# A change to a kernel

A Trainium2 kernel in Tile. Each change is traced through the code before it is run; then its result is given, and at the end why.

## The inputs

From the reference program:

~~~python
D_MODEL = 1024
BATCH = 1
SEQ = 2048
DEPTH = 1
DEC_BATCH = 8
DEC_SEQ = 4
PAST_LEN = 16384
PAGE_SIZE = 128
N_BRANCH = 4
BRANCH_W = D_MODEL // 2
CONV_W = 4
EPS = 1e-6
SSD_HEADDIM = 64
SSD_HEADS = BRANCH_W // SSD_HEADDIM
SSD_GROUPS = 2
SSD_RPG = SSD_HEADS // SSD_GROUPS
SSD_STATE = 64
SSD_CONV_CH = BRANCH_W + 2 * SSD_GROUPS * SSD_STATE
SSD_CHUNK = 128
S5_GROUP = 16
S5_GROUPS = BRANCH_W // S5_GROUP
S5_STATE = 64
ML_HEADS = 4
ML_HEADDIM = BRANCH_W // ML_HEADS
ML_CHUNK = 128
HG_HEADS = 4
HG_HEADDIM = BRANCH_W // HG_HEADS
HG_CHUNK = 64
IN_SPLITS = (BRANCH_W, SSD_CONV_CH, SSD_HEADS,
             BRANCH_W, BRANCH_W,
             BRANCH_W, BRANCH_W, BRANCH_W, ML_HEADS, ML_HEADS,
             BRANCH_W, BRANCH_W, BRANCH_W, BRANCH_W,
             N_BRANCH * D_MODEL)
D_IN = sum(IN_SPLITS)
kernel_name = "hybrid_ssd_s5_mlstm_hgrn2_decode_step"
F32 = jnp.float32
_first_inputs = setup_inputs
_narrow_inputs = setup_inputs
~~~

The reference program's inputs, by name, type and shape:

~~~text
x_prompt: float32 [1, 2048, 1024]
x_sample: float32 [8, 4, 1024]
state_ssd_conv: float32 [1, 8, 3, 768]
state_ssd: float32 [1, 8, 8, 64, 64]
state_s5_re: float32 [1, 8, 32, 64]
state_s5_im: float32 [1, 8, 32, 64]
state_mlstm_conv: float32 [1, 8, 3, 512]
state_mlstm_C: float32 [1, 8, 4, 128, 128]
state_mlstm_n: float32 [1, 8, 4, 128]
state_mlstm_m: float32 [1, 8, 4]
state_hgrn: float32 [1, 8, 4, 128, 128]
norm_w: float32 [1, 1024]
w_in: float32 [1, 1024, 10000]
ssd_conv_w: float32 [1, 4, 768]
ssd_conv_b: float32 [1, 768]
ssd_dt_bias: float32 [1, 8]
ssd_A_log: float32 [1, 8]
ssd_D: float32 [1, 8]
ssd_norm_w: float32 [1, 512]
s5_A_re: float32 [1, 32, 64]
s5_A_im: float32 [1, 32, 64]
s5_B_re: float32 [1, 32, 64, 16]
s5_B_im: float32 [1, 32, 64, 16]
s5_C_re: float32 [1, 32, 16, 64]
s5_C_im: float32 [1, 32, 16, 64]
s5_D: float32 [1, 512]
s5_log_dt: float32 [1, 32]
s5_glu_w: float32 [1, 512, 512]
ml_conv_w: float32 [1, 4, 512]
ml_conv_b: float32 [1, 512]
ml_wq: float32 [1, 4, 128, 128]
ml_wk: float32 [1, 4, 128, 128]
ml_wv: float32 [1, 4, 128, 128]
ml_i_bias: float32 [1, 4]
ml_f_bias: float32 [1, 4]
ml_norm_w: float32 [1, 512]
ml_skip: float32 [1, 512]
hg_lb_logits: float32 [1, 512]
hg_norm_w: float32 [1, 512]
w_branch: float32 [1, 4, 512, 1024]
w_out: float32 [1, 1024, 1024]
final_norm_w: float32 [1024]
~~~

## The kernel

This version passes the check below. Parts that the changes do not touch are left out, as marked.

~~~python
import math
from contextlib import ExitStack
import numpy as np
import concourse.bass as bass
import concourse.tile as tile
from concourse import mybir
F = mybir.dt.float32
FR = mybir.dt.float32r
BF = mybir.dt.bfloat16
I32 = mybir.dt.int32
AF = mybir.ActivationFunctionType
OP = mybir.AluOpType
AX = mybir.AxisListType
PSUM = bass.MemoryType.PSUM
P = 128
NTOK = 2048
NS = 32
NB = 4
TB = 512
TX = TB + NS
# ... lines 21 to 23 left out
WIDX = dict(xbc=0, u=6, gate=10, cx=14, cz=18, co=22, df=26, di=30, dq=34, dg=38, merge=42)
# ... lines 25 to 30 left out
class K:
# ... lines 32 to 45 left out
        self.tm = self.pool("tm", 1)
        self.cm = self.pool("cm", 1)
        self.mp = self.pool("mp", 1)
        self.sp = self.pool("sp", 1)
# ... lines 50 to 56 left out
        self.dq = getattr(nc, DQ)
# ... lines 58 to 61 left out
        self.tri = c[:, CO["tri"]:CO["tri"] + P]
        self.tris = c[0:NS, CO["tris"]:CO["tris"] + NS]
# ... lines 64 to 83 left out
        for _ in range(3):
# ... lines 85 to 88 left out
    def role(self, tag, name):
        return self.mp.tile([P, 645], F, tag="r" + tag, name=name, bufs=ROLES[tag])
    def psum(self, shape, name, dense=False):
        pool = self.pp if dense else self.pm
        t = pool.tile([P, 512], F, tag="pj" if dense else "mx", name=name)
        return t
# ... lines 95 to 125 left out
    def proj_tm(self, nb, src, evac, name, width=256):
# ... lines 127 to 133 left out
    def token_major(self, nb, w, xhi, xlo, name, width, ks=(0, 4, 8)):
# ... lines 135 to 151 left out
            xt = self.tm.tile([P, 1280], F, tag="tm", name=f"xt{nb}_{c}", bufs=TMB)[:, :1024]
# ... lines 153 to 162 left out
                xt = self.tm.tile([P, 1280], F, tag="tm", name=f"xt0_{c}", bufs=TMB)[:, :1024]
# ... lines 164 to 190 left out
    def load_x(self, nb):
        nc = self.nc
        rs = self.xrs
        rb = self.cm.tile([P, TX], F, tag="cm", name=f"rb{nb}", bufs=CMB)
# ... lines 195 to 200 left out
        for k in range(KT):
            xr = self.cm.tile([P, TX], F, tag="t2", name=f"xr{nb}_{k}", bufs=T2B)[:, :TB]
# ... lines 203 to 211 left out
    def small_gates(self, nb):
        nc = self.nc
        ncc = 5 if nb == 0 else 4
        G = self.G
        gt = self.cm.tile([P, TX], F, tag="t2", name=f"gt{nb}", bufs=T2B)
        e, z, z2 = [gt[:, 80 * u:80 * u + 80].rearrange("p (c n) -> p c n", n=16) for u in range(3)]
        fl = lambda t: t[:, :ncc].rearrange("p c n -> p (c n)")
        g2, e2, zz, zz2 = fl(G), fl(e), fl(z), fl(z2)
        nc.vector.scalar_tensor_tensor(e2, g2, -1.0, g2, op0=OP.mult, op1=OP.min)
        nc.scalar.activation(e2, e2, AF.Exp)
# ... lines 222 to 229 left out
        self.dt = self.sp.tile([P, 5, 8], F, tag="dt", name=f"dt{nb}", bufs=2)
# ... lines 231 to 256 left out
    def gates(self, nb, i, first, last):
        nc = self.nc
        if last:
            self.mhi = [self.cm.tile([P, TX], F, tag="cm", name=f"mhi{nb}_{m}", bufs=CMB).bitcast(FR) for m in range(8)]
            self.mlo = [self.role(t, f"mlo{nb}_{m}")[:, :TX].bitcast(FR)
                        for m, t in enumerate("aabcdeff")]
        wb = None
        for m in range(8):
# ... lines 265 to 270 left out
            for (o, n) in self.slices(nb):
                a = self.acc[m][:, o:o + n]
                if not first:
                    th = self.cm.tile([P, TX], F, tag="t2", name=f"gth_{nb}_{i}_{m}_{o}", bufs=T2B)[:, :n]
# ... lines 275 to 286 left out
                if last:
                    mh = self.mhi[m][:, o:o + n]
                    nc.scalar.mul(mh, a, 0.5)
# ... lines 290 to 292 left out
    def out(self, nb):
# ... lines 294 to 296 left out
        ss = self.sp.tile([P, 4, 5], F, tag="oss", name=f"oss{nb}", bufs=1)
# ... lines 298 to 302 left out
        for nq in range(4):
            r = self.tm.tile([P, 5, 256], F, tag="tm", name=f"res{nb}_{nq}", bufs=TMB)
            cs = slice(nq * 256, (nq + 1) * 256)
            if end and nq % 2 == 0:
                fnw = self.cm.tile([P, TX], F, tag="cm", name=f"fnw{nb}_{nq}", bufs=CMB)[:, :512]
                nc.sync.dma_start(fnw, self.i["fnw"][nq * 256:nq * 256 + 512].partition_broadcast(P))
            nc.sync.dma_start(r[:, 0:4], self.i["x"][nb * TB:(nb + 1) * TB, cs].rearrange("(c p) n -> p c n", p=P))
            if nb == 0:
                nc.sync.dma_start(r[:NS, 4], self.i["x"][NTOK:NTOK + NS, cs])
# ... lines 312 to 328 left out
        v = self.sp.tile([P, 5], F, tag="ov", name=f"ov{nb}", bufs=1)
        v2 = self.sp.tile([P, 5], F, tag="ov2", name=f"ov2{nb}", bufs=1)
# ... lines 331 to 336 left out
        nc.sync.dma_start(fnw, self.i["fnw"].partition_broadcast(P))
        for nq in range(4):
            cs = slice(nq * 256, (nq + 1) * 256)
            for (c, o, m) in ch:
                nc.vector.scalar_tensor_tensor(res[nq][:m, c], res[nq][:m, c], rs[:m, c:c + 1], fnw[:m, cs],
                                               op0=OP.mult, op1=OP.mult)
            nc.sync.dma_start(self.o["y"][nb * TB:(nb + 1) * TB, cs].rearrange("(c p) n -> p c n", p=P), res[nq][:, 0:4])
            if nb == 0:
                nc.sync.dma_start(self.o["y"][NTOK:NTOK + NS, cs], res[nq][:NS, 4])
    def out_end(self, nb, nq, c, m, ss, res, fw):
# ... lines 347 to 352 left out
        elif nq == 3 and c in (1, 3, 4):
            lo = c - 1 if c < 4 else 4
            v = self.sp.tile([P, 5], F, tag="ov", name=f"ov{nb}_{c}", bufs=1)[:, :c + 1 - lo]
# ... lines 356 to 359 left out
            for u in (0, 1, 3, 2):
                r = res[u]
                for d in range(lo, c + 1):
                    a, b = r[:m, d], rs[:, d - lo:d - lo + 1]
                    if u in (1, 2):
                        nc.scalar.mul(a, a, b)
# ... lines 366 to 378 left out
    def conv_tile(self, nb, widx, halo, hin, hout, w, b, name, dst=None):
        nc = self.nc
        raw = self.cm.tile([P, RW], F, tag="raw", name=f"raw_{name}_{nb}", bufs=2)
# ... lines 382 to 394 left out
        acc = self.cm.tile([P, TX], F, tag="cm", name=f"cv_{name}_{nb}", bufs=CMB)
# ... lines 396 to 404 left out
        th = self.cm.tile([P, TX], F, tag="t2", name=f"th_{name}_{nb}", bufs=T2B)
        nc.scalar.activation(th[:, :T], acc[:, :T], AF.Tanh, scale=0.5)
        if dst is None:
            dst = [(acc[:, :T], slice(0, P))]
# ... lines 409 to 411 left out
    def ssd_setup(self):
# ... lines 413 to 417 left out
        self.ssd_h = cp.tile([P, 256], F, name="ssd_h")
        nc.vector.memset(self.ssd_h, 0.0)
        self.negA = cp.tile([P, 8], F, name="negA")
        nc.scalar.activation(self.negA, self.rv[:, 16:24], AF.Exp)
# ... lines 422 to 424 left out
    def ssd_inproj(self, nb):
# ... lines 426 to 428 left out
        for j in range(6):
            dst = None
            if j == 5:
                self.CTm = [self.cm.tile([P, TX], F, tag="cm", name=f"CT{nb}_{g}", bufs=CMB) for g in range(2)]
                dst = []
                for g in range(2):
                    nc.gpsimd.memset(self.CTm[g][64 - 64 * g:128 - 64 * g, :T], 0.0)
                    dst.append((self.CTm[g][64 * g:64 * g + 64, :T], slice(64 * g, 64 * g + 64)))
# ... lines 437 to 440 left out
    def ssd_z(self, nb):
        nc = self.nc
        self.zs = []
        self.G = G = self.sp.tile([P, 5, 16], F, tag="G", name=f"G{nb}", bufs=2)
        if nb == 0:
            nc.vector.memset(G, 0.0)
        for q in range(2):
            zt = self.tm.tile([P, 5, 256], F, tag="tm", name=f"zs{nb}_{q}", bufs=TMB)
            def evac(ps, c, m, zt=zt, b=slice(8 * q, 8 * q + 8)):
                nc.scalar.activation(zt[:m, c], ps[:, :256], AF.Tanh, scale=0.5)
                nc.vector.scalar_tensor_tensor(zt[:m, c], zt[:m, c], 1.0, ps[:, :256], op0=OP.add, op1=OP.mult)
                nc.vector.tensor_tensor(G[:m, c, b], ps[:, 256:264], self.rv[:m, b], op=OP.add)
            self.proj_tm(nb, self.i["wz"][2 * q:2 * q + 2], evac, f"z{q}", 264)
            self.zs.append(zt)
            yield
        self.small_gates(nb)
        yield
    def ssd_core(self, nb, c, m):
# ... lines 459 to 473 stand in the diff
            nc.tensor.matmul(pc[:, g, :m], BT, CT[g], start=True, stop=True)
        nc.tensor.transpose(pc[:, 2], BT, self.ident)
        Bt = self.mp.tile([P, P], F, tag="ssdB", name=f"Bt{nm}", bufs=2)[:m]
        nc.scalar.copy(Bt, pc[:, 2])
        px = self.psum(None, f"px{nm}")[:m]
# ... lines 479 to 500 stand in the diff
        y = self.role("d", f"y{nm}")[:m, :512]
        hv = lambda t: t.rearrange("p (h d) -> p h d", h=8)
        nc.vector.tensor_tensor(hv(y), hv(yo), self.ea[:m, c].unsqueeze(2).to_broadcast([m, 8, 64]), op=OP.mult)
        nc.vector.tensor_tensor(y, y, yi, op=OP.add)
        nc.gpsimd.tensor_tensor(y, xs, y, op=OP.add)
        for q in range(2):
            qs = slice(q * 256, (q + 1) * 256)
            nc.gpsimd.tensor_tensor(self.zs[q][:m, c], y[:, qs], self.zs[q][:m, c], op=OP.mult)
            nc.scalar.activation(xs[:, qs], self.zs[q][:m, c], AF.Square, accum_out=self.yss[:m, q, c:c + 1])
    def ssd_mix(self, nb):
        nc = self.nc
        ncc = 5 if nb == 0 else 4
        self.a_all = self.sp.tile([P, 5, 8], F, tag="a_all", name=f"a_all{nb}", bufs=1)
        self.dtq = self.sp.tile([P, 5, 8], F, tag="dtq", name=f"dtq{nb}", bufs=1)
        nc.vector.tensor_tensor(self.a_all[:, :ncc], self.dt[:, :ncc],
                                self.negA.unsqueeze(1).to_broadcast([P, ncc, 8]), op=OP.mult)
        nc.vector.tensor_scalar(self.dtq[:, :ncc], self.dt[:, :ncc], 0.125, None, op0=OP.mult)
        fl = lambda t: t.rearrange("p c h -> p (c h)")
        self.ea = self.sp.tile([P, 5, 8], F, tag="ea", name=f"ea{nb}", bufs=1)
        self.nac = self.sp.tile([P, 5, 8], F, tag="nac", name=f"nac{nb}", bufs=1)
        dec = self.sp.tile([P, 4, 4], F, tag="dec", name=f"dec{nb}", bufs=1)
        self.arow = [self.dp.tile([32, P], F, tag="arow", name=f"arow{nb}", bufs=2)]
        rows = self.cm.tile([P, TX], F, tag="t2", name=f"ssdr{nb}", bufs=T2B)
        pe = self.psum(None, f"pea{nb}")
        nc.tensor.matmul(pe[:, 0:32], self.tri, fl(self.a_all[:, 0:4]), start=True, stop=True)
        nc.tensor.matmul(pe[:, 32:64], self.ones, fl(self.a_all[:, 0:4]), start=True, stop=True)
        nc.scalar.activation(fl(self.ea[:, 0:4]), pe[:, 0:32], AF.Exp)
        for g in range(2):
# ... lines 529 to 534 stand in the diff
        if nb == 0:
            self.arow.append(self.dp.tile([8, NS], F, name="arows"))
            nc.tensor.matmul(pe[:NS, 64:72], self.tris, self.a_all[:NS, 4], start=True, stop=True)
            nc.scalar.activation(self.ea[:NS, 4], pe[:NS, 64:72], AF.Exp)
            nc.vector.tensor_scalar(self.nac[:NS, 4], pe[:NS, 64:72], -1.0, None, op0=OP.mult)
            nc.tensor.transpose(pe[:8, 256:256 + NS], self.nac[:NS, 4], self.ident[:NS, :NS])
            nc.scalar.mul(rows[:8, P:P + NS], pe[:8, 256:256 + NS], -1.0)
            self.dq.dma_start(self.arow[1], rows[:8, P:P + NS])
        self.yss = self.sp.tile([P, 2, 5], F, tag="yss", name=f"yss{nb}", bufs=1)
# ... lines 544 to 562 stand in the diff
        v = self.sp.tile([P, 5], F, tag="yv", name=f"yv{nb}", bufs=1)
        nc.vector.tensor_tensor(v[:, :ncc], self.yss[:, 0, :ncc], self.yss[:, 1, :ncc], op=OP.add)
        nc.vector.tensor_scalar(v[:, :ncc], v[:, :ncc], 1.0 / 512, 4 * EPS, op0=OP.mult, op1=OP.add)
        rs = self.rsqrt(v[:, :ncc], "yr")
        for (c, o, m) in self.chunks(nb):
            for q in range(2):
                nc.scalar.mul(self.zs[q][:m, c], self.zs[q][:m, c], rs[:m, c:c + 1])
        for j in range(4):
            yt = self.zs[j // 2][:, :, (j % 2) * P:(j % 2 + 1) * P]
            hi, lo = self.new_y(nb, 0, j)
            pt = self.psum(None, f"ypt{nb}_{j}")
            for c in range(4):
                nc.tensor.transpose(pt[:, c * P:(c + 1) * P], yt[:, c], self.ident)
            self.split(hi[:, :TB], lo[:, :TB], pt, self.cvec("snw", j))
            if nb == 0:
                pt = self.psum(None, f"ypts{nb}_{j}")
                nc.tensor.transpose(pt[:, :NS], yt[:NS, 4], self.ident[:NS, :NS])
# ... lines 580 to 585 left out
            self.split(hi[:, :T], lo[:, :T], t[:, :T], scale)
    def split(self, hi, lo, src, scale):
        nc = self.nc
        nc.scalar.mul(hi, src, scale)
        nc.vector.scalar_tensor_tensor(lo, src, scale, hi.bitcast(F), op0=OP.mult, op1=OP.subtract)
    def ssd_sample(self, nb):
        nc = self.nc
        a = self.a_all[:NS, 4]
        hh = [self.yp.tile([P, TX], F, tag="yh" if u < 2 else "yl", name=f"ssd_h0{u}", bufs=YB)[:, :512]
              .rearrange("p (b n) -> p b n", b=2) for u in range(4)]
        for u in range(4):
            nc.sync.dma_start(hh[u], self.i["ssd"][:, 2 * u:2 * u + 2])
            nc.gpsimd.tensor_scalar(hh[u], hh[u], 0.5, None, op0=OP.mult)
        tmp = self.cm.tile([P, TX], F, tag="t2", name="ssd_tmp", bufs=T2B)
        am = tmp[:NS, 0:64].rearrange("p (b h) -> p b h", b=8)
        nc.vector.tensor_tensor(am, a.unsqueeze(1).to_broadcast([NS, 8, 8]),
                                self.msb.unsqueeze(2).to_broadcast([NS, 8, 8]), op=OP.mult)
# ... lines 603 to 615 stand in the diff
        Bm = []
        for u in range(2):
            Bm.append(self.role("f", f"Bm{u}")[:NS, :512].rearrange("p (h t) -> p h t", h=4))
            nc.vector.tensor_tensor(Bm[u], Bt.unsqueeze(1).to_broadcast([NS, 4, P]),
                                    self.msb[:, 4 * u:4 * u + 4].unsqueeze(2).to_broadcast([NS, 4, P]), op=OP.mult)
        yo = self.psum(None, "yos")[:NS]
        for g in range(2):
            gs = slice(g * 64, (g + 1) * 64)
            cs = slice(g * 256, (g + 1) * 256)
            for b in range(8):
                nc.tensor.matmul(yo[:, cs], Cm[:, g, b], hh[b // 2][:, b % 2], start=(b == 0), stop=(b == 7))
        self.ssd_y(nb, 4, NS, yi, yo, xs)
        for b in range(8):
            hv = hh[b // 2][:, b % 2].rearrange("p (r d) -> p r d", r=4)
            nc.vector.tensor_tensor(hv, hv, dec[:, b].unsqueeze(2).to_broadcast([P, 4, 64]), op=OP.mult)
        for b2 in range(4):
            st = self.psum(None, f"sts{b2}").rearrange("p (b n) -> p b n", b=2)
            for b in range(2):
                for g in range(2):
                    gs = slice(g * 64, (g + 1) * 64)
                    nc.tensor.matmul(st[gs, b], Bm[b2 // 2][:, (b2 % 2) * 2 + b, gs], xde[:, g * 256:(g + 1) * 256],
                                     start=True, stop=True)
            nc.vector.tensor_tensor(hh[b2], hh[b2], st, op=OP.add)
# ... lines 639 to 641 left out
    def ssd_final(self):
        nc = self.nc
        h = self.role("b", "ssdhf")[:, :256]
        nc.vector.tensor_scalar(h, self.ssd_h, 2.0, None, op0=OP.mult)
        nc.sync.dma_start(self.o["p_ssd"], h)
        nc.sync.dma_start(self.o["p_ssd_conv"], self.ssd_halo)
    def hg_setup(self):
        nc, cp = self.nc, self.cp
        self.S = [cp.tile([P, P], F, name=f"hgS{h}") for h in range(4)]
        for h in range(4):
            nc.gpsimd.memset(self.S[h], 0.0)
# ... lines 653 to 656 left out
        nc.scalar.activation(e, e, AF.Exp)
# ... lines 658 to 668 left out
    def silu2(self, nb, widx, name):
        nc = self.nc
        t = self.cm.tile([P, TX], F, tag="cm", name=f"{name}_{nb}", bufs=CMB)
# ... lines 672 to 676 left out
    def tm_copy(self, nb, widx, name):
        t = self.tm.tile([P, 5, 256], F, tag="tm", name=f"{name}_{nb}", bufs=TMB)
        self.proj_tm(nb, self.i["win"][widx:widx + 2], lambda ps, c, m: self.nc.scalar.copy(t[:m, c], ps), name)
        return t
    def hg_head(self, nb, h):
        nc = self.nc
        if h % 2 == 0:
            self.hv = self.tm_copy(nb, WIDX["di"] + h, f"hv{h}")
            yield
        v = self.hv[:, :, (h % 2) * P:(h % 2 + 1) * P]
        T = TX if nb == 0 else TB
        nm = f"{nb}_{h}"
        f = self.cm.tile([P, TX], F, tag="cm", name=f"hf{nm}", bufs=CMB)
        k0 = self.cm.tile([P, TX], F, tag="cm", name=f"hk0{nm}", bufs=CMB)
        def evac(ps, o, n):
            th = self.cm.tile([P, TX], F, tag="t2", name=f"hth{nm}_{o}", bufs=T2B)[:, :n]
# ... lines 693 to 698 left out
        q = self.silu2(nb, WIDX["dq"] + h, f"hq{h}")
        qC = self.cm.tile([P, TX], F, tag="cm", name=f"hqc{nm}", bufs=CMB)
        nc.vector.tensor_tensor(qC[:, :T], q[:, :T], f[:, :T], op=OP.mult)
        X1 = self.role(HXR, f"hx{nm}")
        kR = self.cm.tile([P, TX], F, tag="cm", name=f"hk{nm}", bufs=CMB)
# ... lines 704 to 710 left out
        Cn = self.role("c", f"hC{nm}")
# ... lines 712 to 714 left out
        gs = self.silu2(nb, WIDX["dg"] + h, f"hgs{h}")
        yield
        c4 = lambda t: t[:, :512].rearrange("p (c t) -> p c t", c=4)
        att = c4(self.role("a", f"hatt{nm}"))
        atts = None
        if nb == 0:
            atts = self.sp.tile([NS, NS], F, tag="atts", name=f"hatts{h}", bufs=2)
        pa = self.psum(None, f"hpa{nm}_d")
        for c in range(4):
            cs = slice(c * P, (c + 1) * P)
            nc.tensor.matmul(pa[:, cs], k0[:, cs], q[:, cs], start=True, stop=True)
        mk = self.cst[:, CO["lvl"]:CO["lvl"] + P]
        nc.vector.tensor_tensor(att, c4(pa), mk.unsqueeze(1).to_broadcast([P, 4, P]), op=OP.mult)
# ... lines 728 to 731 left out
        for l in range(1, 7):
            m = 1 << l
            pa = self.psum(None, f"hpa{nm}_{l}")
            if l == 1:
                for c in range(4):
                    cs = slice(c * P, (c + 1) * P)
                    nc.tensor.matmul(pa[:, cs], kR[:, cs], X1[:, cs], start=True, stop=True)
# ... lines 739 to 743 left out
                for (at, ps, w) in todo:
# ... lines 745 to 752 left out
                    bc = lambda t: t.unsqueeze(1).to_broadcast([w, n4[0], n4[1], 2])
                    nc.vector.copy_predicated(av[:, :, :, 1::2], bc(mkd), pv[:, :, :, 0:2])
                    nc.vector.copy_predicated(av[:, :, :, 2:4], bc(mku), pv[:, :, :, 2:4])
            elif m <= 16:
# ... lines 757 to 764 left out
                nc.vector.copy_predicated(av, mk.rearrange("p (b m) -> p b m", m=m).unsqueeze(1)
# ... lines 766 to 793 left out
        krt = c4(self.role("b", f"hkrt{nm}"))
# ... lines 795 to 797 left out
        S = self.S[h]
        for c in range(4):
            nc.tensor.matmul(pd[:, c], krt[:, c], v[:, c], start=True, stop=True)
        for c in range(4):
            nc.tensor.matmul(po[:, c], att[:, c], v[:, c], start=True, stop=False)
            nc.tensor.matmul(po[:, c], qC[:, c * P:(c + 1) * P], S, start=False, stop=True)
            nc.vector.scalar_tensor_tensor(S, S, C[:, co + c:co + c + 1], pd[:, c], op0=OP.mult, op1=OP.add)
        ncc = 5 if nb == 0 else 4
        on = self.role("e", f"hon{nm}").rearrange("p (c t) -> p c t", c=5)[:, :, 0:P]
        ss = self.sp.tile([P, 5], F, tag="hss", name=f"hss{nm}", bufs=2)
# ... lines 808 to 814 left out
        vv = self.sp.tile([P, 5], F, tag="hvv", name=f"hvv{nm}", bufs=2)
        nc.vector.tensor_scalar(vv[:, :ncc], ss[:, :ncc], 1.0 / P, EPS * 4 * P, op0=OP.mult, op1=OP.add)
        rs = self.rsqrt(vv[:, :ncc], "hr")
        nc.vector.tensor_tensor(on[:, 0:4], po, rs[:, 0:4].unsqueeze(2).to_broadcast([P, 4, P]), op=OP.mult)
# ... lines 819 to 822 left out
        nc.vector.scalar_tensor_tensor(gs[:, :TB], pt, nw, gs[:, :TB], op0=OP.mult, op1=OP.mult)
        if nb == 0:
            nc.scalar.mul(on[:NS, 4], pos, rs[:NS, 4:5])
            pt = self.psum(None, f"hpts{nm}")
            nc.tensor.transpose(pt[:, :NS], on[:NS, 4], self.ident[:NS, :NS])
            nc.vector.scalar_tensor_tensor(gs[:, TB:TX], pt[:, :NS], nw, gs[:, TB:TX], op0=OP.mult, op1=OP.mult)
        self.yt.setdefault(3, ([], 0.5))[0].append(gs)
    def hg_sample(self, nb, h, v, atts, kR, qC, C4):
        nc = self.nc
        S0 = self.tm.tile([P, 1280], F, tag="tm", name=f"hS0{h}", bufs=TMB)[:, :1024].rearrange("p (b v) -> p b v", b=8)
        nc.sync.dma_start(S0, self.i["hgrn"][:, h])
        qk = self.role("d", f"hqm{h}")
        qm = qk[:, :256].rearrange("p (b t) -> p b t", b=8)
        nc.vector.tensor_tensor(qm, qC[:, TB:TX].unsqueeze(1).to_broadcast([P, 8, NS]), self.mbt, op=OP.mult)
# ... lines 837 to 844 left out
        nc.vector.tensor_tensor(S0, S0, C4.unsqueeze(2).to_broadcast([P, 8, P]), op=OP.mult)
        for u in range(2):
            pd = self.psum(None, f"hpds{h}_{u}").rearrange("p (b v) -> p b v", b=4)
            us = slice(4 * u, 4 * u + 4)
            vm = self.role("f", f"hvm{h}_{u}")[:NS, :512].rearrange("p (b t) -> p b t", b=4)
            nc.vector.tensor_tensor(vm, v[:NS, 4].unsqueeze(1).to_broadcast([NS, 4, P]),
                                    self.msb[:, us].unsqueeze(2).to_broadcast([NS, 4, P]), op=OP.mult)
# ... lines 852 to 855 left out
    def hg_final(self):
        for h in range(4):
            self.nc.sync.dma_start(self.o["p_hgrn"][:, h], self.S[h])
    def ml_setup(self):
# ... lines 860 to 869 left out
        self.m0 = cp.tile([4, 8], F, name="m0")
        nc.sync.dma_start(self.m0, self.i["ml_m"])
        self.n0 = cp.tile([P, 4, 8], F, name="n0")
        nc.sync.dma_start(self.n0, self.i["ml_n"])
        ng = cp.tile([P, P + NS], F, name="neg")
        nc.sync.dma_start(ng, self.i["neg"])
        self.neg, self.negs = ng[:, :P], ng[:NS, P:]
        self.mlM = [self.dp.tile([P, P], F, name=f"mlM{h}") for h in range(4)]
        for h in range(4):
            wt = self.cm.tile([P, TX], F, tag="t2", name=f"mlwt{h}", bufs=T2B)[:, :2 * P]
# ... lines 880 to 882 left out
            m = self.cm.tile([P, TX], F, tag="t2", name=f"mlMs{h}", bufs=T2B)[:, :P]
# ... lines 884 to 887 left out
    def ml_rows(self, nb):
        nc = self.nc
        T = TX if nb == 0 else TB
        row = lambda n: self.cm.tile([P, TX], F, tag="cm", name=f"{n}{nb}", bufs=CMB)
# ... lines 892 to 904 left out
        for c in range(4):
            cs = slice(c * P, (c + 1) * P)
            nc.vector.tensor_tensor_scan(b[:, cs], self.ones[0:4], lf[:, cs], 0.0, OP.mult, OP.add)
        if nb == 0:
            sv = lambda t: t[:, TB:TX].rearrange("p (b t) -> p b t", b=8)
            l3, i3, b3, m3 = sv(lf), sv(ir), sv(b), sv(mr)
# ... lines 911 to 940 left out
        pc = self.psum(None, f"mlcs{nb}")
# ... lines 942 to 953 left out
    def ml_head(self, nb, h):
# ... lines 955 to 957 left out
            self.so = self.tm.tile([P, 5, 256], F, tag="tm", name=f"so{h}_{nb}", bufs=TMB)
# ... lines 959 to 963 left out
        nm = f"{nb}_{h}"
# ... lines 965 to 971 left out
        xs = raw[:, 3 + TB:].rearrange("p (b t) -> p b t", b=8)[:, :, 3:7]
# ... lines 973 to 975 left out
        q = self.cm.tile([P, TX], F, tag="cm", name=f"mq{nm}", bufs=CMB)
# ... lines 977 to 994 left out
        nc.gpsimd.tensor_tensor(W, W, self.neg.unsqueeze(1).to_broadcast([P, 4, P]), op=OP.add)
# ... lines 996 to 1000 left out
        for c in range(4):
            cs = slice(c * P, (c + 1) * P)
# ... lines 1003 to 1027 left out
        st = self.sp.tile([P, 5, 6], F, tag="mlst", name=f"mlst{nm}", bufs=2)
# ... lines 1029 to 1031 left out
        for (lo, hi, m) in [(0, 4, P)] + ([(4, 5, NS)] if nb == 0 else []):
# ... lines 1033 to 1037 left out
            hv = nd[:m, lo:hi, 0:128]
# ... lines 1039 to 1047 left out
        for (c, o, m) in self.chunks(nb):
            hv = nd[:m, c, 0:128]
# ... lines 1050 to 1060 left out
    def ml_sample(self, h, w, xc, xs, nd, KS):
        nc = self.nc
        ss = slice(TB, TX)
        C0 = self.tm.tile([P, 1280], F, tag="tm", name=f"mC0{h}", bufs=TMB)[:, :1032].rearrange("p (b v) -> p b v", b=8)
# ... lines 1065 to 1082 left out
        nc.vector.tensor_tensor(W, W, self.negs, op=OP.add)
        nc.scalar.activation(W, W, AF.Exp, bias=self.mlc[:NS, 4, 0, h:h + 1])
# ... lines 1085 to 1093 left out
        nc.vector.tensor_tensor(qm, q.unsqueeze(1).to_broadcast([P, 8, NS]), self.mbt, op=OP.mult)
# ... lines 1095 to 1101 left out
        cs = self.mcs[:, 16 + h * 8:24 + h * 8]
        nc.vector.tensor_tensor(C0, C0, cs.unsqueeze(2).to_broadcast([P, 8, 129]), op=OP.mult)
# ... lines 1104 to 1116 left out
    def ml_final(self):
        nc = self.nc
        for h in range(4):
            wk = self.mp.tile([P, 3, P], F, tag="mlw", name=f"mlwf{h}", bufs=2)[:, 0]
            nc.sync.dma_start(wk, self.i["mlw"][h, :, 1])
            pc = self.psum(None, f"mlCf{h}")[:, :129]
# ... lines 1123 to 1144 left out
        nc.vector.tensor_tensor(x, p, ni.bitcast(F), op=OP.mult)
# ... lines 1146 to 1180 left out
        tt(cs, b, cq, op=OP.mult)
        tt(u, a, sq, op=OP.mult)
        tt(cs, cs, u, op=OP.subtract)
    def cmul(self, outr, outi, xr, xi, yr, yi, shape):
# ... lines 1185 to 1190 left out
        t1, t2 = f(self.s5t[0]), f(self.s5t[1])
        nc.vector.tensor_tensor(t1, xi, yi, op=OP.mult)
        nc.gpsimd.tensor_tensor(t2, xi, yr, op=OP.mult)
        nc.vector.tensor_tensor(outr, xr, yr, op=OP.mult)
        nc.gpsimd.tensor_tensor(outi, xr, yi, op=OP.mult)
        nc.vector.tensor_tensor(outr, outr, t1, op=OP.subtract)
        nc.vector.tensor_tensor(outi, outi, t2, op=OP.add)
    def s5_setup(self):
# ... lines 1199 to 1206 left out
        tile = lambda n: self.cm.tile([P, TX], F, tag="cm", name=n, bufs=CMB)
# ... lines 1208 to 1222 left out
        sn, cs = t16("sn"), t16("cs")
        self.sincos(th, sn, cs)
        ar, ai = t16("ar"), t16("ai")
        tt(ar, mag, cs, op=OP.mult)
# ... lines 1227 to 1271 left out
        for _ in range(3):
# ... lines 1273 to 1283 left out
        for hf in range(2):
            ct, st, nt = [tile(f"s5{n}{hf}")[:, :512].rearrange("p (g k) -> p g k", g=8) for n in ("cos", "sin", "neg")]
# ... lines 1286 to 1308 left out
        Bt = v4(tile("s5Bt"))
# ... lines 1310 to 1318 left out
        for q in range(4):
            gs = slice(4 * q, 4 * q + 4)
# ... lines 1321 to 1323 left out
            cx = lambda t: t[:, gs].unsqueeze(3).to_broadcast(sh)
            jx = lambda t: t[:, gs].unsqueeze(2).to_broadcast(sh)
            XB = [gcj(big("s5Xr")), gcj(big("s5Xi"))]
            self.cmul(*XB, cx(Bt[:, 0]), cx(Bt[:, 1]), jx(dn[0]), jx(dn[1]), sh)
# ... lines 1328 to 1340 left out
            nc.gpsimd.tensor_tensor(Dm.rearrange("p (g c) -> p g c", c=16), Db[:, 8 * q:8 * q + 8],
                                    self.ident[:, 7::8].unsqueeze(1).to_broadcast([P, 8, 16]), op=OP.mult)
# ... lines 1343 to 1349 left out
            for j2 in range(2):
# ... lines 1351 to 1355 left out
                for j in range(4):
                    for h in range(2):
                        jj = 4 * j2 + j
                        nc.scalar.mul(gcj(T[h])[:, :, :, jj], pt[:, j, 4 * h:4 * h + 4], self.mrow[:, jj:jj + 1])
# ... lines 1360 to 1363 left out
            nc.scalar.mul(LC[1], LC[1], -1.0)
# ... lines 1365 to 1369 left out
    def s5_inproj(self, nb):
# ... lines 1371 to 1374 left out
        if nb == 0:
            self.us = [[dram(f"us{v}", q, 8) for v in range(2)] for q in range(4)]
            self.gs = [dram("gs", q, 8) for q in range(4)]
        rows = lambda t: t.rearrange("g (c j) k -> (g c) (j k)", j=8)
        for q in range(4):
            ut = self.cm.tile([P, TX], F, tag="cm", name=f"s5u{nb}_{q}", bufs=CMB)
            if nb == 0:
                us = self.cm.tile([P, TX], F, tag="t2", name=f"s5us{q}", bufs=T2B)[:, :128]
# ... lines 1383 to 1392 left out
            self.dq.dma_start(rows(self.ud[q]), ut[:, :TB])
            if nb == 0:
                for v in range(2):
                    self.dq.dma_start(rows(self.us[q][v]), us[:, 64 * v:64 * v + 64])
            yield
    def s5_quarter(self, nb, q):
        nc = self.nc
        tt = nc.vector.tensor_tensor
        nm = f"{nb}_{q}"
        samp = nb == 0
        n = 72 if samp else 64
        o = 8 - (n - 64)
        chunked = lambda t: t.rearrange("g r k -> r g k")
        U = self.role("a", f"s5U{nm}")[:, :640].rearrange("p (g k) -> p g k", g=8)
        self.dq.dma_start(U[:, :, 8:72], chunked(self.ud[q]))
        if samp:
            for v in range(2):
                self.dq.dma_start(U[:, :, 72 * v:72 * v + 8], chunked(self.us[q][v]))
        big = lambda nme: self.tm.tile([P, 1280], F, tag="tm", name=f"{nme}{nm}", bufs=TMB)[:, :1024]
        LB = big("s5b")
        self.dq.dma_start(LB, self.dLB[q])
        LB = LB.rearrange("p (g m) -> p g m", g=8)
        tab = big("s5t")
        self.dq.dma_start(tab, self.dTab[q])
        gp = [slice(0, 4), slice(4, 8)] if samp else [slice(0, 8)]
        E = []
        for i, gs in enumerate(gp):
            w = gs.stop - gs.start
            E.append(self.psum(None, f"s5E{nm}_{i}")[:, :w * n].rearrange("p (g k) -> p g k", g=w))
            for g in range(w):
                nc.tensor.matmul(E[i][:, g], LB[:, gs.start + g], U[:, gs.start + g, 8:8 + n], start=True, stop=True)
# ... lines 1424 to 1426 left out
        half = [(slice(0, 64), slice(64, 128)), (slice(64, 128), slice(0, 64))]
        r8 = self.r8[:, 8 * q:8 * q + 8]
        rho = t8(self.role("c", f"s5r{nm}"))
        nc.gpsimd.tensor_copy(rho[:, :, 1:64], r8.unsqueeze(2).to_broadcast([P, 8, 63]))
        nc.gpsimd.memset(rho[:, :, 0:1], 0.0)
        Fs = t8(self.role("b", f"s5F{nm}"))
        Bv = t8(self.role("d", f"s5B{nm}"))
        for i, gs in enumerate(gp):
            for (a, b) in half:
                tt(Bv[a, gs], E[i][b, :, 0:64], sinb[b, gs], op=OP.mult)
            tt(Fs[:, gs], E[i][:, :, 0:64], cosb[:, gs], op=OP.mult)
# ... lines 1438 to 1440 left out
        inj = self.sp.tile([P, 8], F, tag="s5inj", name=f"s5inj{nm}", bufs=2)
        tt(inj, hc, r8, op=OP.mult)
        tt(Fs[:, :, 0], Fs[:, :, 0], inj, op=OP.add)
        Gs = t8(self.role("f", f"s5G{nm}"))
        fl = lambda t: t.rearrange("p g k -> p (g k)")
        nc.vector.tensor_tensor_scan(fl(Gs), fl(rho), fl(Fs), 0.0, OP.mult, OP.add)
        H = self.role("f", f"s5H{nm}")[:, :584].rearrange("p (g k) -> p g k", g=8)
        if samp:
            self.dq.dma_start(H[:, :, 0:8], self.i["s5h"][:, 8 * q:8 * q + 8])
# ... lines 1450 to 1455 left out
        if samp:
            hn = self.sp.tile([P, 8, 8], F, tag="s5hn", name=f"s5hn{q}", bufs=1)
            hs = self.sp.tile([P, 8, 8], F, tag="s5hs", name=f"s5hs{q}", bufs=1)
            for (a, b) in half:
                self.dq.dma_start(hs[a], self.i["s5h"][b, 8 * q:8 * q + 8])
            a4 = [self.a4[:, v, 8 * q:8 * q + 8].unsqueeze(2).to_broadcast([P, 8, 8]) for v in range(2)]
            tt(hs, hs, a4[1], op=OP.mult)
            tt(hn, H[:, :, 0:8], a4[0], op=OP.mult)
            tt(hn, hn, hs, op=OP.add)
            for i, gs in enumerate(gp):
                tt(hn[:, gs], hn[:, gs], E[i][:, :, 64:72], op=OP.add)
            self.dq.dma_start(self.o["s_s5"][:, 8 * q:8 * q + 8], hn)
        yield
        Tz = big("s5T")
        self.dq.dma_start(Tz, self.dT[q])
        Tz = Tz.rearrange("p (g m) -> p g m", g=8)
        LC = big("s5c")
        self.dq.dma_start(LC, self.dLC[q])
        LC = LC.rearrange("p (g m) -> p g m", g=8)
        gt = self.role("e", f"s5g{nm}")[:, :576].rearrange("p (g k) -> p g k", g=8)
        for i in range(2):
            gs = slice(4 * i, 4 * i + 4)
# ... lines 1478 to 1482 left out
            th = self.cm.tile([P, TX], F, tag="t2", name=f"s5th{nm}_{i}", bufs=T2B)[:, :4 * n] \
# ... lines 1484 to 1488 left out
            nc.vector.scalar_tensor_tensor(gt[:, gs, o:72], th, 1.0, py, op0=OP.add, op1=OP.mult)
        self.dq.dma_start(chunked(self.gd[q]), gt[:, :, 8:72])
        if samp:
            self.dq.dma_start(chunked(self.gs[q]), gt[:, :, 0:8])
    def s5_out(self, nb):
        nc = self.nc
        T = TX if nb == 0 else TB
        m1, gh, gl = [], [], []
        self.yt[1] = (m1, 0.125)
# ... lines 1498 to 1501 left out
        for q in range(4):
            g = self.cm.tile([P, TX], F, tag="t2", name=f"s5gr{nb}_{q}", bufs=T2B)
            self.dq.dma_start(g[:, :TB], self.gd[q].rearrange("g (c j) k -> (g c) (j k)", j=8))
            if nb == 0:
                self.dq.dma_start(g[:, TB:TX], self.gs[q].rearrange("g (c j) k -> (g c) (j k)", j=8)[:, 0:NS])
            hi = self.cm.tile([P, TX], F, tag="cm", name=f"s5gh{nb}_{q}", bufs=CMB).bitcast(FR)
            if q % 2 == 0:
                los = self.tm.tile([P, 1280], F, tag="tm", name=f"s5gl{nb}_{q}", bufs=TMB).bitcast(FR)
# ... lines 1510 to 1514 left out
            gs = self.silu2(nb, WIDX["gate"] + q, f"s5gs{q}")
            nc.vector.tensor_tensor(nat(gs), nat(gs), pv(g), op=OP.mult)
            if nb == 0:
                nc.vector.tensor_tensor(nats(gs), nats(gs), pvs(g), op=OP.mult)
            m1.append(gs)
            yield
        for m in range(4):
# ... lines 1522 to 1525 left out
            th = self.cm.tile([P, TX], F, tag="t2", name=f"s5sg{nb}_{m}", bufs=T2B)
# ... lines 1527 to 1534 left out
            nc.vector.scalar_tensor_tensor(nat(m1[m]), pv(th), 1.0, nat(m1[m]), op0=OP.add, op1=OP.mult)
            if nb == 0:
                nc.vector.scalar_tensor_tensor(nats(m1[m]), pvs(th), 1.0, nats(m1[m]), op0=OP.add, op1=OP.mult)
# ... lines 1538 to 1544 left out
    def main(self):
# ... lines 1546 to 1548 left out
        for nb in range(self.nblocks):
            self.y, self.yt = {}, {}
            more = nb + 1 < self.nblocks
            run = dict(z=self.ssd_z(nb), x=self.ssd_inproj(nb), u=self.s5_inproj(nb), S=self.ssd_mix(nb),
                       o=self.s5_out(nb), M=self.merge_first(nb, 0), O=self.out(nb), P=prev, w=self.s5_setup(),
# ... lines 1554 to 1561 left out
            for step in steps(ORDER0 if nb == 0 else ORDER):
                if step == "f3" and not more:
                    self.finals()
                if step in once:
                    once[step]()
                else:
                    next(run[step], None)
            prev = run["O"]
        for _ in prev:
            pass
    def finals(self):
        self.ssd_final()
        self.hg_final()
        self.ml_final()
        self.s5_final()
def steps(order):
    for s in order.split():
# ... lines 1579 to 1591 stand in the diff
CMB = 13
T2B = 3
ROLES = dict(a=2, b=1, c=1, d=1, e=1, f=2)
YB = 4
WRB = 3
WHB = 3
LOD = 640
PPB = 3
HXR = "f"
def consts():
    c = np.zeros((P, NCO), np.float32)
    r = np.arange(P)
    c[:, 0:128] = np.eye(P)
    c[:, CO["tri"]:CO["tri"] + P] = r[:, None] <= r[None, :]
    c[:, CO["lvl"]:CO["lvl"] + P] = r[:, None] == r[None, :] - r[None, :] % 2
    for l in range(1, 5):
        n = 1 << l
# ... lines 1609 to 1614 left out
    c[:NS, CO["tris"]:CO["tris"] + NS] = same & (q[:, None] <= q[None, :])
# ... lines 1616 to 1636 left out
def layout(d):
# ... lines 1638 to 1659 left out
    o["neg"] = neg_consts()
# ... lines 1661 to 1665 left out
    st = lambda a: np.moveaxis(pair(a), 0, 2).reshape((P, 16) + a.shape[2:])
    ldt = np.broadcast_to(g["s5_log_dt"][0][:, None], (32, 64))
    o["s5p"] = np.concatenate([st(g["s5_A_re"][0]), st(g["s5_A_im"][0]), st(ldt)], 1)
    o["s5B"] = np.stack([st(g["s5_B_re"][0]), st(g["s5_B_im"][0])], 1)
    o["s5C"] = np.stack([st(g["s5_C_re"][0].transpose(0, 2, 1)), st(g["s5_C_im"][0].transpose(0, 2, 1))], 1)
# ... lines 1671 to 1724 left out
~~~

## The check

Each version is built for the chip and then run in the instruction-level simulator with its race detector on. The run must end, and the outputs must be finite and agree with the reference within bounds. A version can fail by a data race, a semaphore race, a deadlock, NaN or inf, wrong values, a read of memory that it has not written, or a refusal by the build. The simulator fills memory that was never written with NaN and refuses most reads of bytes that still belong to an earlier tile. Tile gives a tile its slot at its first write; tiles of one tag take their slots in the order in which the code first writes them, while other ready work may be reordered; a deadlock over slots is found when the kernel is built.

## Change 1, to the kernel above

~~~diff
--- before.py
+++ after.py
@@ -459,15 +459,14 @@
         nc = self.nc
         samp = m == NS
         o = c * P
-        neg = self.negs if samp else self.neg
         nm = f"{nb}_{c}"
-        D = self.tm.tile([P, 1280], F, tag="tm", name=f"D{nm}", bufs=TMB)[:m, :8 * m]
-        self.dq.dma_start(D, self.arow[c // 4][8 * (c % 4):8 * (c % 4) + 8]
-                          .rearrange("h t -> (h t)").partition_broadcast(m))
-        D = D.rearrange("p (h t) -> p h t", h=8)
-        nc.gpsimd.tensor_tensor(D, D, neg.unsqueeze(1).to_broadcast([m, 8, m]), op=OP.add)
-        for h in range(8):
-            nc.scalar.activation(D[:, h], D[:, h], AF.Exp, bias=self.nac[:m, c, h:h + 1])
+        D = [self.cm.tile([P, TX], F, tag="cm", name=f"D{nm}_{g}", bufs=CMB)[:m, :4 * m] for g in range(2)]
+        for g in range(2):
+            r = 8 * (c % 4) + 4 * g
+            self.dq.dma_start(D[g], self.arow[c // 4][r:r + 4].rearrange("h t -> (h t)").partition_broadcast(m))
+            D[g] = D[g].rearrange("p (h t) -> p h t", h=4)
+            for h in range(4):
+                nc.scalar.activation(D[g][:, h], D[g][:, h], AF.Exp, bias=self.nac[:m, c, 4 * g + h:4 * g + h + 1])
         pc = self.psum(None, f"pc{nm}").rearrange("p (r t) -> p r t", r=4)[:m]
         BT, CT = self.xbc[4][:, o:o + m], [t[:, o:o + m] for t in self.CTm]
         for g in range(2):
@@ -479,22 +478,42 @@
         for j in range(4):
             nc.tensor.transpose(px[:, j * P:(j + 1) * P], self.xbc[j][:, o:o + m], self.ident)
         hv = lambda t: t.rearrange("p (h d) -> p h d", h=8)
+        mul = lambda e, out, v: e.tensor_tensor(hv(out), hv(px), v.unsqueeze(2).to_broadcast([m, 8, 64]), op=OP.mult)
+        xdt = self.role("be"[c % 2], f"xdt{nm}")[:m, :512]
+        mul(nc.vector, xdt, self.dtq[:m, c])
+        tri = self.tris if samp else self.tri
+        cb = self.cm.tile([P, TX], F, tag="t2", name=f"cb{nm}", bufs=T2B)[:m, :2 * m].rearrange("p (g t) -> p g t", g=2)
+        nc.vector.tensor_tensor(cb, pc[:, 0:2, :m], tri.unsqueeze(1).to_broadcast([m, 2, m]), op=OP.mult)
+        for g in range(2):
+            nc.vector.scalar_tensor_tensor(D[g], D[g], 1.0, cb[:, g:g + 1].to_broadcast([m, 4, m]),
+                                           op0=OP.min, op1=OP.mult)
+        xde = self.role("cf"[c % 2], f"xde{nm}")[:m, :512]
+        mul(nc.vector, xde, self.dte[:m, c])
         xs = self.role("a", f"xs{nm}")[:m, :512]
         nc.scalar.copy(xs, px)
-        xdt = self.role("b", f"xdt{nm}")[:m, :512]
-        nc.vector.tensor_tensor(hv(xdt), hv(xs), self.dtq[:m, c].unsqueeze(2).to_broadcast([m, 8, 64]), op=OP.mult)
         nc.gpsimd.tensor_tensor(hv(xs), hv(xs), self.Dh[:m].unsqueeze(2).to_broadcast([m, 8, 64]), op=OP.mult)
-        xde = self.role("c", f"xde{nm}")[:m, :512]
-        te = self.te_s if samp else D[:, :, 127]
-        nc.vector.tensor_tensor(hv(xde), hv(xdt), te.unsqueeze(2).to_broadcast([m, 8, 64]), op=OP.mult)
-        for g in range(2):
-            Dg = D[:, 4 * g:4 * g + 4]
-            nc.vector.tensor_tensor(Dg, Dg, pc[:, g:g + 1, :m].to_broadcast([m, 4, m]), op=OP.mult)
-        yi = self.psum(None, f"yi{nm}")[:m]
+        return D, xdt, xs, xde, Bt, CT
+    def ssd_intra(self, nb, c, m, D, xdt):
+        nc = self.nc
+        yi = self.psum(None, f"yi{nb}_{c}")[:m]
         for h in range(8):
             hs = slice(h * 64, (h + 1) * 64)
-            nc.tensor.matmul(yi[:, hs], D[:, h], xdt[:, hs], start=True, stop=True)
-        return yi, xs, xde, Bt, CT
+            nc.tensor.matmul(yi[:, hs], D[h // 4][:, h % 4], xdt[:, hs], start=True, stop=True)
+        return yi
+    def ssd_chunk(self, nb, c, dec, D, xdt, xs, xde, Bt, CT):
+        nc = self.nc
+        yo = self.psum(None, f"yo{nb}_{c}")
+        st = self.psum(None, f"st{nb}_{c}")
+        yi = self.ssd_intra(nb, c, P, D, xdt)
+        for g in range(2):
+            gs = slice(g * 64, (g + 1) * 64)
+            cs = slice(g * 256, (g + 1) * 256)
+            nc.tensor.matmul(yo[:, cs], CT[g], self.ssd_h, start=True, stop=True)
+            nc.tensor.matmul(st[gs, 0:256], Bt[:, gs], xde[:, cs], start=True, stop=True)
+        self.ssd_y(nb, c, P, yi, yo, xs)
+        hv = self.ssd_h.rearrange("p (r d) -> p r d", r=4)
+        nc.vector.tensor_tensor(hv, hv, dec[:, c].unsqueeze(2).to_broadcast([P, 4, 64]), op=OP.mult)
+        nc.vector.tensor_tensor(self.ssd_h, self.ssd_h, st[:, 0:256], op=OP.add)
     def ssd_y(self, nb, c, m, yi, yo, xs):
         nc = self.nc
         nm = f"{nb}_{c}"
@@ -529,6 +548,10 @@
             gs = slice(g * 64, (g + 1) * 64)
             nc.scalar.activation(dec[gs], pe[gs, 32:64].rearrange("p (c h) -> p c h", h=8)[:, :, 4 * g:4 * g + 4], AF.Exp)
         nc.vector.tensor_scalar(fl(self.nac[:, 0:4]), pe[:, 0:32], -1.0, None, op0=OP.mult)
+        self.dte = self.sp.tile([P, 5, 8], F, tag="dte", name=f"dte{nb}", bufs=1)
+        nc.vector.tensor_tensor(fl(self.dte[:, 0:4]), fl(self.nac[:, 0:4]), pe[:, 32:64], op=OP.add)
+        nc.scalar.activation(fl(self.dte[:, 0:4]), fl(self.dte[:, 0:4]), AF.Exp)
+        nc.vector.tensor_tensor(self.dte[:, 0:4], self.dte[:, 0:4], self.dtq[:, 0:4], op=OP.mult)
         nc.tensor.transpose(pe[:32, 128:256], fl(self.nac[:, 0:4]), self.ident)
         nc.scalar.mul(rows[:32, 0:P], pe[:32, 128:256], -1.0)
         self.dq.dma_start(self.arow[0], rows[:32, 0:P])
@@ -544,19 +567,12 @@
         if nb == 0:
             nc.vector.memset(self.yss, 1.0)
         yield
-        for c in range(4):
-            yi, xs, xde, Bt, CT = self.ssd_core(nb, c, P)
-            yo = self.psum(None, f"yo{nb}_{c}")
-            st = self.psum(None, f"st{nb}_{c}")
-            for g in range(2):
-                gs = slice(g * 64, (g + 1) * 64)
-                cs = slice(g * 256, (g + 1) * 256)
-                nc.tensor.matmul(yo[:, cs], CT[g], self.ssd_h, start=True, stop=True)
-                nc.tensor.matmul(st[gs, 0:256], Bt[:, gs], xde[:, cs], start=True, stop=True)
-            self.ssd_y(nb, c, P, yi, yo, xs)
-            hv = self.ssd_h.rearrange("p (r d) -> p r d", r=4)
-            nc.vector.tensor_tensor(hv, hv, dec[:, c].unsqueeze(2).to_broadcast([P, 4, 64]), op=OP.mult)
-            nc.vector.tensor_tensor(self.ssd_h, self.ssd_h, st[:, 0:256], op=OP.add)
+        core = {}
+        for c in (0, 1, -1, 2, -2, 3, -3, -4):
+            if c >= 0:
+                core[c] = self.ssd_core(nb, c, P)
+            else:
+                self.ssd_chunk(nb, -1 - c, dec, *core.pop(-1 - c))
             yield
         if nb == 0:
             self.ssd_sample(nb)
@@ -603,13 +619,14 @@
         pe = self.psum(None, "peas")
         nc.tensor.matmul(pe[:NS, 8:16], self.ustrs, a, start=True, stop=True)
         nc.tensor.matmul(pe[:, 64:128], self.ones[:NS], am.rearrange("p b h -> p (b h)"), start=True, stop=True)
-        self.te_s = self.sp.tile([NS, 8], F, tag="te_s", name="te_s", bufs=1)
-        nc.scalar.activation(self.te_s, pe[:NS, 8:16], AF.Exp)
+        nc.scalar.activation(self.dte[:NS, 4], pe[:NS, 8:16], AF.Exp)
+        nc.vector.tensor_tensor(self.dte[:NS, 4], self.dte[:NS, 4], self.dtq[:NS, 4], op=OP.mult)
         dec = tmp[:, 64:96].rearrange("p (b h) -> p b h", b=8)
         for g in range(2):
             gs = slice(g * 64, (g + 1) * 64)
             nc.scalar.activation(dec[gs], pe[gs, 64:128].rearrange("p (b h) -> p b h", b=8)[:, :, 4 * g:4 * g + 4], AF.Exp)
-        yi, xs, xde, Bt, CT = self.ssd_core(nb, 4, NS)
+        D, xdt, xs, xde, Bt, CT = self.ssd_core(nb, 4, NS)
+        yi = self.ssd_intra(nb, 4, NS, D, xdt)
         Cm = self.role("b", "Cm")[:, :512].rearrange("p (g b t) -> p g b t", g=2, b=8)
         for g in range(2):
             nc.vector.tensor_tensor(Cm[:, g], CT[g].unsqueeze(1).to_broadcast([P, 8, NS]), self.mbt, op=OP.mult)
@@ -1579,13 +1596,8 @@
         name, n = (s.split("*") + ["1"])[:2]
         for _ in range(int(n)):
             yield name
-ORDER0 = ("z*2 i x*3 z w u x*3 u*2 S u S*3 w S*2 w*7 q2*2 q0 M q0*2 M*2 q1 M*5 q1 g0*8 q1 q2 q3 o q3*2 o*6 r "
-          "m0*2 o m1*2 f1 m0*2 m1 m0*2 g1*2 m1*2 m2 m3 m2*2 g1 m2*2 g1*2 m2 h0 h1 h0 m3*2 g1 m3 g1 h0 g1 h1 "
-          "h0*3 m3 h1 f2 h1 g2 h1 g2*3 h0 g2 h1 g2 h2*6 h3*4 g2 h2 h3 g2 h3 f3 g3*8 O*2 s l*4 O l O l*3 O")
-ORDER = ("u x u z q0*2 x u q0 z q1*2 M z u x*3 q2*2 x q1 M*2 q3*3 M S M*2 q2 S M S*4 o r M m0 o m0 m1 m0*2 o "
-         "m0 g0 m1 g0*2 m1 m0 g0 h0 m1 g0*3 o m1 m2 m3 m2 o m2 g0 m2 o*3 f1 m2 m3 g1 m2 h1 g1*3 m3*2 g1*4 h0 s "
-         "m3 f2 h0*2 g2 h1 h0*2 h1*2 g2 h0 h1 g2 h1 h2*4 h3*2 h2 g2*2 h2 h3*2 h2 g2*2 h3 g2 h3 f3 g3*8 O l*4 O "
-         "l*4 O*3")
+ORDER0 = ('z*2 i x*3 z w u x*3 u*2 w S u S*6 w S*4 w*6 q2*2 q0 M q0*2 M*2 q1 M*5 q1 g0*8 q1 q2 q3 o q3*2 o*6 r m0*2 o m1*2 f1 m0*2 m1 m0*2 g1*2 m1*2 m2 m3 m2*2 g1 m2*2 g1*2 m2 h0 h1 h0 m3*2 g1 m3 g1 h0 g1 h1 h0*3 m3 h1 f2 h1 g2 h1 g2*3 h0 g2 h1 g2 h2*6 h3*4 g2 h2 h3 g2 h3 f3 g3*8 O*2 s l*4 O l O l*3 O')
+ORDER = ('u x u z q0*2 x u q0 z q1*2 M z u x*3 q2*2 x q1 M*2 q3*3 M S M*2 q2 S*2 M S*7 o r M m0 o m0 m1 m0*2 o m0 g0 m1 g0*2 m1 m0 g0 h0 m1 g0*3 o m1 m2 m3 m2 o m2 g0 m2 o*3 f1 m2 m3 g1 m2 h1 g1*3 m3*2 g1*4 h0 s m3 f2 h0*2 g2 h1 h0*2 h1*2 g2 h0 h1 g2 h1 h2*4 h3*2 h2 g2*2 h2 h3*2 h2 g2*2 h3 g2 h3 f3 g3*8 O l*4 O l*4 O*3')
 WW = 1056
 DQ = "sync"
 TMB = 4
~~~

### Trace

1. The diff, in order.
 - `ssd_core` start: D becomes two `cm` tiles (`D{nm}_0/1`) instead of one `tm` tile. The `neg` add is removed.
 - `ssd_core` body: `xdt` goes to role b or e, `xde` to c or f, both read from PSUM `px`. A new `cb` uses tag `t2`. D becomes min(D, 1) times `cb`.
 - `ssd_intra` and `ssd_chunk` are split out, with PSUM `yo`, `st`, `yi`.
 - `ssd_mix`: a new `sp` tile `dte`, and the chunk loop runs in the order 0, 1, -1, 2, -2, 3, -3, -4.
 - `ssd_sample`: `te_s` is replaced by `dte[:NS, 4]`, and the call is split.
 - `ORDER0` and `ORDER`: the S counts change and one `w` moves.

2. Does dropping the mask leave wrong entries above the allowed triangle? D[s,t] = exp(A_t - A_s): partition s comes from `bias=self.nac[...]`, column t from the `arow` row. The constant `tri` is `r[:, None] <= r[None, :]`, one where s <= t. `pc[:, g, :m]` is matmul(BT, CT), hence also [s,t]. So `cb` is zero wherever s > t. Kept entries have A_t - A_s <= 0 if the decay is negative, so `min` leaves them, apart from rounding near 1. For the sample, `tris` is `same & (q[:, None] <= q[None, :])`, which also zeroes pairs of different sequences. The algebra is the same.

3. What if exp overflows where s > t? ScalarE would give +inf, and `op0=OP.min` with 1.0 runs before `op1=OP.mult`. Thus inf becomes 1, then 1 * 0 = 0; inf * 0 is never formed. The size of dt*A is in unseen inputs. An inf could stand in a tile for a moment, but it cannot reach `yi`, since the matmul reads D after the clamp.

4. `dte` for chunks: `nac` is -A_s and `pe[:, 32:64]` is the total from the `ones` matmul. Their sum is A_127 - A_s, the exponent of the old `D[:, :, 127]`. After Exp it is multiplied by `dtq`. The old `xde` was xs*dtq*te; the new one is px*dte. Both 32-column ranges are in (c h) order. The new add has one PSUM input and one SBUF input, within VectorE's limit of one PSUM tensor input as the Trainium skill's PSUM page states it.

5. Is `dte[:, 0:4]` read before it is written? It is written in the setup part before the first `yield`; core 0 runs on the next call. `dte[:NS, 4]` is written by the Exp from `pe[:NS, 8:16]` and scaled by `dtq[:NS, 4]`, before `self.ssd_core(nb, 4, NS)`. `dtq` covers `:ncc`, which is 5 at nb = 0. Only 32 partitions of column 4 are written and only `self.dte[:m, c]` with m = 32 is read.

6. Shapes and row indices. For c = 3, g = 1: r = 24 + 4 = 28, rows 28:32 of the 32-row `arow[0]`; 4*128 = 512 columns fit `TX` = 544. For c = 4: `arow[1]`, r = 0 and 4, rows 0:4 and 4:8 of 8; 4*32 = 128 columns. `cb` needs 256 columns at most. The bias index `4 * g + h` reaches 7. `D[h // 4][:, h % 4]` picks the same head.

7. Operands: `cb` has PSUM `pc` and SBUF `tri`; `mul` has PSUM `px` and an SBUF broadcast; the clamp has two SBUF inputs, both starting at partition 0. GpSimd touches only `xs` and `Dh` here, no PSUM. ScalarE's copy of `px` and the VectorE reads share a bank, but Tile's bank tracking orders two engines within a tensor.

8. Can the pipelined role slots block? After cores 0 and 1: xdt0 in b, xdt1 in e, xde0 in c, xde1 in f, xs0 and xs1 fill a (2), Bt0 and Bt1 fill `ssdB` (2). Chunk 0 then consumes xdt0, xde0, Bt0 and xs0; its `y` uses d. Core 2 needs b, c, one a and one `ssdB`: each wait points at a chunk 0 reader earlier in the code. Core 3 likewise needs e, a and `ssdB`, freed by chunk 1, and a slot of f. At the end -3 and -4 pop cores 2 and 3. `core.pop(-1 - c)` gives 0, 1, 2, 3, and the returned six values match the `ssd_chunk` parameters.

9. Sample: core 4 has xdt in b and xde in c. `Cm` also takes b (one slot). `ssd_intra` is called before `Cm` is written, so b's last reader stands earlier. `Bm` takes both f slots, while `xde` is in c. Then `tmp` and `cb` use two of three `t2` slots, and no cycle appears.

10. PSUM: `pc` and `px` are finished inside `ssd_core`. A chunk holds `yo`, `st`, `yi` until `ssd_y` and the state add, as the old loop did. Nothing crosses from a core to a chunk in PSUM. The eight `yi` matmuls each start and stop on disjoint columns, so clearing bits of the bank loses no sum.

11. `cm` has 13 slots. Five `xbc` tiles plus two `CTm` give 7. Two cores in flight add 4, so 11. In the code, core 2 writes its pair only after chunk 0 has read its own. Two slots remain for other work at the same time.

12. Who else works during S? In `ORDER`, `q2` ends before core 0, and then only one `M` falls between core 1 and chunk 0; `gates` takes its eight `cm` tiles and its roles only if `last`. In `ORDER0`, `u` comes before core 0 with a short-lived `ut`. One `w` comes after the setup call and six steps, when cores 2 and 3 are open. `s5_setup` takes `cm` tiles through `tile`, and its yields and live tiles are left out. Would that wedge? Chunks 2 and 3 take no `cm` tile, so they can release their four if their PSUM allocation does not wait on `w`. The printed lines neither show nor exclude that wait.

13. Step counts. `ssd_mix` shows one setup yield, eight loop yields and a tail: 10 calls. `ORDER` gives 1 + 2 + 7 = 10. `ORDER0` gives 1 + 6 + 4 = 11; the eleventh is `next(run[step], None)` on a finished generator, harmless. `w` totals 9 before (1+1+7) and 9 after (1+1+1+6).

14. State order: chunk c reads `ssd_h` in the `yo` matmul, then scales and adds; chunks run 0, 1, 2, 3, so the recurrence is kept. The D loads read `arow`, a pool tile with tracked writes.

15. Weighing: data paths, shapes and role reuse close. The riskiest new access is `cm` held across steps, with 11 of 13 slots beside the unseen `s5_setup`; for the printed code the chunk order `(0, 1, -1, 2, -2, 3, -3, -4)` bounds it. A transient inf is second, closed by `op0=OP.min`. No failure follows from the printed lines; the forecast is a pass, with deadlock as the remaining risk.

Verdict before the run: it passes the check (chance of passing: 77 in 100).

### Result

The version produced NaN or inf.

~~~text
NonfiniteError: dt.float32@D2_2_1_18157_set+256:[[544, 128], [1, 128]]_acted has 147 nonfinite elements, 0.897216796875%
~~~

## Trying a fix

The simulator stops at the output of a ScalarE activation: 147 nonfinite elements in `D2_2_1`, which is nb 2, c 2, g 1. Offset 256 with m = 128 is h = 2, hence head 6; 147 of 128 * 128 is the printed 0.897 percent. The Exp computes exp(A_t - A_s). Where s > t the difference is positive under negative decay, and above about 88 it overflows fp32. The change removed the `neg` add that sent those entries to zero. Step 3 foresaw the inf but judged it harmless; `op0=OP.min` acts only after the Exp has written it. A repair must bound the exponent before the Exp. Adding `nac` and taking the minimum with 0 on VectorE does so without restoring `neg`. The sample call shares these lines; the exponents of `dte` are sums that stay non-positive.

~~~diff
--- before.py
+++ after.py
@@ -467,5 +467,7 @@
             D[g] = D[g].rearrange("p (h t) -> p h t", h=4)
             for h in range(4):
-                nc.scalar.activation(D[g][:, h], D[g][:, h], AF.Exp, bias=self.nac[:m, c, 4 * g + h:4 * g + h + 1])
+                nc.vector.tensor_scalar(D[g][:, h], D[g][:, h], self.nac[:m, c, 4 * g + h:4 * g + h + 1], 0.0,
+                                        op0=OP.add, op1=OP.min)
+            nc.scalar.activation(D[g], D[g], AF.Exp)
         pc = self.psum(None, f"pc{nm}").rearrange("p (r t) -> p r t", r=4)[:m]
         BT, CT = self.xbc[4][:, o:o + m], [t[:, o:o + m] for t in self.CTm]
~~~

Every exponent is at most 0, so Exp gives values from 0 to 1; `cb` still zeroes the forbidden entries. Kept entries change only where rounding made a difference positive, and the old clamp already cut those to 1. No tile or slot is added, and the run had reached nb = 2, so the slot deadlock feared before did not occur in the build. The remaining risks are the mix of a pointer scalar and an immediate in `tensor_scalar`, and a later fault hidden so far. Chance of passing: 90 in 100.

The patched version passed the check.

The run confirms that a bounded exponent keeps the Exp finite and that no further fault shows in the simulator; the patched version was not run on a chip. This cures the fault and keeps the change whole: `neg` stays out. It puts a VectorE add and min per head before the Exp, and leaves `op0=OP.min` in the product with `cb` needless. What `neg` held is a guess at left-out lines, as is the sign of the sample's `dte` exponent, which rests on `ustrs`.

## Why change 1 failed

The deciding rule is the check's own "NaN or inf", applied to an intermediate as the message shows: a value that a later instruction would discard still counts. Before the change, `nc.gpsimd.tensor_tensor(D, D, neg...)` stood before the Exp and likely protected these lines; the values in `neg` are not printed.

On a chip (not run) min(inf, 1) is 1 and 1 * 0 is 0, so by the code's arithmetic the result would be right: likely only the checker objects.

The trace in hindsight. Step 3 went wrong. It found the event itself, "An inf could stand in a tile for a moment", then closed it with "it cannot reach `yi`". That assumed that only values reaching a result matter. The printed check lists "NaN or inf" as a failure, and the run shows that it applies to a ScalarE activation's output as well; step 15 again counted the transient as harmless.

The size of dt*A is indeed unprinted, but the code gave the hint: a clamp to 1.0 after Exp is useful mainly when exponents above zero occur, and the removed `neg` add had likely kept masked entries out of that range before Exp. A cumulative sum over the 128 steps of one chunk makes a spread above 88.7 plausible.

Step 2 is sound on the algebra, but asked only about the final masked value. The recounts in steps 6, 12 and 13 hold: rows 28:32, `w` 9 and 9, S 10 and 11 calls. The deadlock risk in step 12 was named as open; the patched version keeps the same slots and step order, and passed.

To carry over. When a change moves a mask from before an Exp to after it, bound the exponent of the masked entries: a later min or zero product does not help if the checker rejects an inf in the activation's own output.
